# A change to a kernel

A Trainium2 kernel in raw Bass. Each change is traced through the code before it is run; then its result is given, and at the end why.

## The inputs

From the reference program:

~~~python
D_MODEL = 1024
BATCH = 1
SEQ = 256
DEPTH = 2
N_EVEN = (DEPTH + 1) // 2
N_ODD = DEPTH // 2
HEAD_DIM = 64
N_HEADS = D_MODEL // HEAD_DIM
N_KV_HEADS = 4
GROUP = N_HEADS // N_KV_HEADS
Q_WIDTH = N_HEADS * HEAD_DIM
KV_WIDTH = N_KV_HEADS * HEAD_DIM
QKV_WIDTH = Q_WIDTH + 2 * KV_WIDTH
WINDOW = 128
BLOCK = 128
NEG_INF = -1e30
POOL_WINDOWS = (2, 4, 8, 16)
N_POOL_GROUPS = len(POOL_WINDOWS)
POOL_GROUP_DIM = D_MODEL // N_POOL_GROUPS
D_FF = 2816
N_EXPERTS = 8
TOP_K = 2
D_FF_EXPERT = 3584
RMS_EPS = 1e-5
kernel_name = "hybrid_swa_sink_alibi_pool_moe_trunk"
_drawn_inputs = setup_inputs
def setup_inputs(seed: int = 0) -> dict:
    key = jax.random.key(seed)
    ks = jax.random.split(key, 24)
    f32 = jnp.float32
    nrm = lambda k, shape, scale: jax.random.normal(k, shape, f32) * scale
    gain = lambda k, shape: 1.0 + 0.05 * jax.random.normal(k, shape, f32)
    return {
        "x": jax.random.normal(ks[0], (BATCH, SEQ, D_MODEL), f32),
        "attn_norm": gain(ks[1], (N_EVEN, D_MODEL)),
        "attn_w_qkv": nrm(ks[2], (N_EVEN, D_MODEL, QKV_WIDTH), D_MODEL ** -0.5),
        "attn_sinks": nrm(ks[3], (N_EVEN, N_HEADS), 0.5),
        "attn_w_o": nrm(ks[4], (N_EVEN, Q_WIDTH, D_MODEL), Q_WIDTH ** -0.5),
        "ffn_norm": gain(ks[5], (N_EVEN, D_MODEL)),
        "ffn_w_gate": nrm(ks[6], (N_EVEN, D_MODEL, D_FF), D_MODEL ** -0.5),
        "ffn_w_up": nrm(ks[7], (N_EVEN, D_MODEL, D_FF), D_MODEL ** -0.5),
        "ffn_w_down": nrm(ks[8], (N_EVEN, D_FF, D_MODEL), D_FF ** -0.5),
        "pool_norm": gain(ks[9], (N_ODD, D_MODEL)),
        "pool_w": nrm(ks[10], (N_ODD, N_POOL_GROUPS, POOL_GROUP_DIM, POOL_GROUP_DIM), POOL_GROUP_DIM ** -0.5),
        "pool_scale": gain(ks[11], (N_ODD, D_MODEL)),
        "moe_norm": gain(ks[12], (N_ODD, D_MODEL)),
        "moe_w_router": nrm(ks[13], (N_ODD, D_MODEL, N_EXPERTS), D_MODEL ** -0.5),
        "moe_w_gate": nrm(ks[14], (N_ODD, N_EXPERTS, D_MODEL, D_FF_EXPERT), D_MODEL ** -0.5),
        "moe_w_up": nrm(ks[15], (N_ODD, N_EXPERTS, D_MODEL, D_FF_EXPERT), D_MODEL ** -0.5),
        "moe_w_down": nrm(ks[16], (N_ODD, N_EXPERTS, D_FF_EXPERT, D_MODEL), D_FF_EXPERT ** -0.5),
        "final_norm": gain(ks[17], (D_MODEL,)),
    }
def setup_inputs(seed=0):
    import zlib
    import numpy as np
    out = dict(_drawn_inputs(seed))
    spreads = {}
    factors = {}
    for name, (base, spread) in spreads.items():
        noise = np.random.default_rng([zlib.crc32(name.encode()), seed]).standard_normal(out[name].shape)
        drawn = base * np.exp(spread * noise) if base else spread * noise
        out[name] = __import__('jax').numpy.asarray(drawn.astype(out[name].dtype))
    for name, factor in factors.items():
        out[name] = (out[name] * factor).astype(out[name].dtype)
    return out
~~~

## The kernel

This version passes the check below. Parts that the changes do not touch are left out, as marked.

~~~python
from contextlib import ExitStack
import concourse.bass as bass
from concourse import mybir
F32 = mybir.dt.float32
I32 = mybir.dt.int32
U32 = mybir.dt.uint32
ALU = mybir.AluOpType
ACT = mybir.ActivationFunctionType
AX_X = mybir.AxisListType.X
P = 128
BANK = 512
D, S, T = 1024, 256, 2
KD = D // P
# ... lines 14 to 16 left out
NE, FE = 8, 3584
# ... lines 18 to 22 left out
FFN_TILES = (6, 6, 5, 5)
NFT = sum(FFN_TILES)
FH = FE // 2
FJ = FH // 4
NI = FH // P
ID = NI // 2
BASE, EXT = 64, 32
CAP = BASE + EXT
ROUNDS = -(-S // CAP)
NIT = ROUNDS * NE
C_QKV, C_WO, C_FFN = 0, 3, 5
# ... lines 34 to 44 left out
class Steps:
    def __init__(self, eng, sem):
        self.eng, self.sem, self.n, self.loop = eng, sem, 0, 0
    def step(self, ins):
        ins.then_inc(self.sem, 1)
        self.n += 1
    def wait(self):
        self.eng.wait_ge(self.sem, self.n + self.loop)
    def link(self, ins):
        self.step(ins)
        self.wait()
def trunk_kernel(nc, x, attn_norm, attn_w_qkv, attn_sinks, attn_w_o, ffn_norm, ffn_w_gate, ffn_w_up,
                 ffn_w_down, pool_norm, pool_w, pool_scale, moe_norm, moe_w_router, moe_w_gate,
                 moe_w_up, moe_w_down, final_norm, out):
    with ExitStack() as ctx:
        def sb(name, shape, dt=F32):
            return ctx.enter_context(nc.sbuf_tensor(name, shape, dt))
        def sem(name):
            return ctx.enter_context(nc.semaphore(name))
        bank = [ctx.enter_context(nc.psum_tensor(f"bank{i}", [P, BANK], F32)) for i in range(8)]
        ring = [sb(f"ring{i}", [P, SLOT]) for i in range(SLOTS)]
        xres = sb("xres", [P, T, D])
        nrm = sb("nrm", [P, T, D])
        hT = sb("hT", [P, KD, S])
        arena = sb("arena", [P, 11264])
        ident = sb("ident", [P, P])
        upper = sb("upper", [P, P])
        ones = sb("ones", [P, P])
# ... lines 73 to 75 left out
        final_b = sb("final_b", [P, D])
        sinks_b = sb("sinks_b", [P, NH])
        router = sb("router", [P, KD, NE])
        dist = sb("dist", [P, 2 * P])
        band = sb("band", [P, 4, S + P])
        iota_i = sb("iota_i", [P, 2 * P], I32)
        iota_f = sb("iota_f", [P, 2 * P])
        slot_id = sb("slot_id", [P, 2 * P])
# ... lines 84 to 86 left out
        std = sb("std", [P, T])
        rstd = sb("rstd", [P, T])
        def view(at, *shape):
            n = 1
            for d in shape:
                n *= d
            v = arena[:, at:at + n]
            if len(shape) == 2:
                v = v.rearrange("p (a b) -> p a b", a=shape[0])
            elif len(shape) == 3:
                v = v.rearrange("p (a b c) -> p a b c", a=shape[0], b=shape[1])
            elif len(shape) == 4:
                v = v.rearrange("p (a b c d) -> p a b c d", a=shape[0], b=shape[1], c=shape[2])
            return v
# ... lines 101 to 108 left out
        poolT = view(0, KD, S)
        xg = view(0, KD, CAP)
        hid = view(768, FH)
        hidx = view(768 + FH, FH)
        hg = view(768 + 2 * FH, NI, P)
        hgx = view(768 + 3 * FH, NI, BASE)
# ... lines 115 to 122 stand in the diff
        dispw = sb("dispw", [P, T, 2 * P])
        negm = sb("negm", [P, 2, 8])
        rsum = sb("rsum", [P, 2, 8])
        esink = sb("esink", [P, 2, 8])
        rden = sb("rden", [P, 2, 8])
        lg = sb("lg", [P, T, NE])
        top = sb("top", [P, T, 8])
        topi = sb("topi", [P, T, 8], U32)
        gate2 = sb("gate2", [P, T, 4])
        pick = sb("pick", [P, T, 2, NE])
        mask = sb("mask", [P, T, NE])
        comb = sb("comb", [P, T, NIT + 1])
        slot = sb("slot", [P, T, NIT + 1])
        cnt = sb("cnt", [P, NE])
        flagf = sb("flagf", [P, NIT + 4])
        flags = sb("flags", [P, NIT + 4], I32)
        OVER, LAST = NIT + 2, NIT + 3
# ... lines 140 to 144 left out
        dve_step = sem("dve_step")
# ... lines 146 to 157 left out
        std_ready = sem("std_ready")
        nrm_ready = sem("nrm_ready")
        x_ready = sem("x_ready")
        tr_done = sem("tr_done")
        hT_ready = sem("hT_ready")
# ... lines 163 to 175 left out
        gu_done = sem("gu_done")
        silu_ready = sem("silu_ready")
        a_ready = sem("a_ready")
        down0_done = sem("down0_done")
        pooled = sem("pooled")
        poolT_ready = sem("poolT_ready")
        mix_done = sem("mix_done")
        logits_done = sem("logits_done")
        mask_ready = sem("mask_ready")
        gap_ready = sem("gap_ready")
        rank_done = sem("rank_done")
        flags_ready = sem("flags_ready")
        disp_ready = sem("disp_ready")
        dispw_ready = sem("dispw_ready")
        gather_done = sem("gather_done")
# ... lines 191 to 204 left out
        down_done = sem("down_done")
        downx_done = sem("downx_done")
        y_ready = sem("y_ready")
        yx_ready = sem("yx_ready")
        ctr_done = sem("ctr_done")
        sc_ready = sem("sc_ready")
        scat_done = sem("scat_done")
# ... lines 212 to 217 stand in the diff
        wo = attn_w_o[0].rearrange("(m b i p) n -> m b p i n", m=2, b=2, i=4)
        wg0 = ffn_w_gate[0].rearrange("(k p) n -> p k n", p=P)
        wu0 = ffn_w_up[0].rearrange("(k p) n -> p k n", p=P)
        wd0 = ffn_w_down[0].rearrange("(k p) n -> p k n", p=P)
        pw = pool_w[0].rearrange("g (k p) n -> p (g k) n", p=P)
        stream = []
# ... lines 224 to 244 left out
        tiles = [sum(FFN_TILES[:j + 1]) for j in range(4)]
# ... lines 246 to 255 left out
        def _(sp):
            xt = x[0].rearrange("(t p) d -> t p d", p=P)
            sp.dma_start(xres[:, 0, :], xt[0]).then_inc(x_in[0], 16)
# ... lines 259 to 261 left out
            sp.dma_start(xres[:, 1, :], xt[1]).then_inc(x_in[1], 16)
            for n, parts in enumerate(stream):
                if n == 2:
                    for dst, src, w in ((sinks_b, attn_sinks[0:1, :], NH), (scale_b, pool_scale[0:1, :], D),
                                        (final_b, final_norm.rearrange("(a d) -> a d", a=1), D)):
                        sp.dma_start(dst[:, :], src.broadcast_to([P, w])).then_inc(bcast_in, 16)
                    sp.dma_start(router[:, :, :],
                                 moe_w_router[0].rearrange("(k p) e -> p k e", p=P)).then_inc(bcast_in, 16)
                if n >= SLOTS:
                    sp.wait_ge(*read_by[n - SLOTS])
                for dst, src in parts:
                    sp.dma_start(dst, src).then_inc(full[n % SLOTS], 16)
            def load_expert(it, e, first=False):
                for c in range(PER_IT):
                    if c >= SLOTS:
                        b = c - SLOTS
                        sp.wait_ge(up_done if b % 2 else gate_done, 4 * it + b // 2 + 1)
                        sp.wait_ge(gux_done, 4 * it + b // 2 + 1)
                    elif first:
                        sp.wait_ge(*read_by[C_MOE - SLOTS + c])
                    else:
                        sp.wait_ge(down_done, 4 * it + c - 3)
                        sp.wait_ge(downx_done, 4 * it + c - 3)
                    s = moe_slot(c)
                    if c < 8:
# ... lines 287 to 290 left out
                        for h in range(2):
                            sp.dma_start(dst[:, :, h, :], w[:, :, h, c // 2, :]).then_inc(full[s], 16)
                    else:
                        w = moe_w_down[0, bass.ds(e, 1)].rearrange("o (c i p) n -> (o p) c i n",
                                                                   p=P, i=ID)
                        sp.dma_start(cols(s, ID, D), w[:, c - 8]).then_inc(full[s], 16)
# ... lines 297 to 299 left out
            sp.wait_ge(flags_ready, 1)
            over = sp.value_load(flags[0:1, OVER:OVER + 1], min_val=0, max_val=1)
            with sp.If(over > 0):
                for r in range(1, ROUNDS):
                    with sp.Fori(0, NE, 1) as e:
                        load_expert(e + r * NE, e)
# ... lines 306 to 314 stand in the diff
            own = Steps(pool, pool_step)
            def select(t, pattern, base, mult, op, fill):
                own.link(nc.gpsimd.affine_select(out=t, in_=t, compare_op=op, fill=fill, base=base,
                                                 pattern=pattern, channel_multiplier=mult))
            own.step(nc.gpsimd.memset(eps_t[:, :], EPS))
            own.link(nc.gpsimd.memset(ident[:, :], 0.0))
# ... lines 321 to 324 left out
            own.link(nc.gpsimd.tensor_copy(dist[:, :], iota_i[:, :]))
            select(dist[:, :], [[-1, 2 * P]], P, 1, ALU.is_ge, FAR)
            select(dist[:, :], [[1, 2 * P]], -1, -1, ALU.is_ge, FAR)
            nc.gpsimd.memset(cnt[:, :], 0.0).then_inc(dist_ready, 1)
            own.step(nc.gpsimd.memset(ones[:, :], 1.0))
            own.link(nc.gpsimd.memset(upper[:, :], 1.0))
# ... lines 331 to 341 stand in the diff
                b0 = band[:, g, 0:S]
                b1 = band[:, g, S:S + P]
                for b, n in ((b0, S), (b1, P)):
                    select(b, [[1, n]], 0, -1, ALU.is_ge, 0.0)
                    select(b, [[-1, n]], w - 1, 1, ALU.is_ge, 0.0)
# ... lines 347 to 354 stand in the diff
        @block.scalar
        def _(act):
            own = Steps(act, act_step)
            def preload(func):
                own.wait()
                own.step(nc.scalar.activation(warm[:, :], eps_t[:, :], func))
            act.wait_ge(ident_ready, 1)
            own.step(nc.scalar.activation(warm[:, :], eps_t[:, :], ACT.Sqrt))
            def norm(q, t):
                if q == 0:
                    act.wait_ge(x_in[t], 16)
                else:
                    act.wait_ge(x_ready, T * (q - 1) + t + 1)
                own.link(nc.scalar.activation(nrm[:, t, :], xres[:, t, :], ACT.Square,
                                              accum_out=ssq[:, t:t + 1]))
                nc.scalar.activation(std[:, t:t + 1], ssq[:, t:t + 1], ACT.Sqrt, bias=eps_t[:, 0:1],
                                     scale=1.0 / D).then_inc(std_ready, 1)
            for t in range(T):
                norm(0, t)
            def queries(m):
                for i in (2 * m, 2 * m + 1):
                    act.wait_ge(qkv_done, i + 3)
                    nc.scalar.activation(qT[:, 2 * i:2 * i + 2, :],
                                         bank[4 + i][:, :].rearrange("p (a s) -> p a s", a=2),
                                         ACT.Copy, scale=HD ** -0.5).then_inc(q_ready, 1)
# ... lines 380 to 389 left out
            def keep_pT(u):
                if u >= 1:
                    act.wait_ge(pv_done, u)
                for bt, b, kt in batches_of(u):
                    act.wait_ge(pt_done, bt + 1)
                    nc.scalar.activation(pT[:, b, kt, :, :],
                                         bank[4 + bt % 2][:, :].rearrange("p (i q) -> p i q", i=4),
                                         ACT.Copy).then_inc(pt_ready, 1)
            def keep_o(u, m, n):
                act.wait_ge(pv_done, u + 1)
                nc.scalar.activation(oT[:, 4 * m:4 * m + 4, n * P:n * P + P],
                                     bank[6 + u % 2][:, :].rearrange("p (i q) -> p i q", i=4),
                                     ACT.Copy).then_inc(o_ready, 1)
# ... lines 403 to 414 left out
            for u in range(NFT):
                act.wait_ge(gu_done, u + 1)
                if u >= 2:
                    act.wait_ge(a_ready, u - 1)
                nc.scalar.activation(silu0[:, u % 2, :], bank[u % 4][:, 0:S], ACT.Silu).then_inc(silu_ready, 1)
# ... lines 420 to 428 left out
            def expert(it):
                ext = act.value_load(flags[0:1, bass.ds(it + 1, 1)], min_val=0, max_val=1)
                for j in range(4):
# ... lines 432 to 442 left out
                    with act.Else():
                        act.sem_inc(silx_ready, 1)
                for b in (0, 2):
                    act.wait_ge(htr_done, 4 * it + b + 1)
                    i, n = 4 * b, min(4, NI - 4 * b)
                    nc.scalar.activation(hg[:, i:i + n, :],
                                         bank[HTR_BANK[b]][:, 0:n * P].rearrange("p (i s) -> p i s", i=n),
                                         ACT.Copy).then_inc(hgA_ready, 1)
                with act.If(ext > 0):
                    act.wait_ge(hxtr_done, 2 * it + 1)
                    nc.scalar.activation(hgx[:, 0:7, :],
                                         bank[6][:, 0:7 * 64].rearrange("p (i s) -> p i s", i=7),
# ... lines 455 to 465 stand in the diff
            with act.If(over > 0):
                with act.Fori(NE, NIT, 1) as it:
                    expert(it)
            with act.Else():
                pass
# ... lines 471 to 485 stand in the diff
            def keep_hT(t, gi, banks, first):
                for kh in range(2):
                    n = 2 * t + kh
                    dve.wait_ge(tr_done, first + n + 1)
                    gained(hT[:, 4 * kh:4 * kh + 4, t * P:t * P + P],
                           bank[banks + n][:, :].rearrange("p (k s) -> p k s", k=4),
                           gi + 4 * kh, 4).then_inc(hT_ready, 1)
            def add_x(t, banks, wait, value):
                dve.wait_ge(wait, value)
                for h in range(2):
                    xs = xres[:, t, h * BANK:h * BANK + BANK]
                    ins = nc.vector.tensor_tensor(xs, bank[banks + 2 * t + h][:, :], xs, ALU.add)
                    if h == 0:
                        own.step(ins)
                    else:
                        own.wait()
                        ins.then_inc(x_ready, 1)
# ... lines 503 to 505 left out
            nc.vector.tensor_copy(gains[:, :], bank[7][:, 0:4 * KD]).then_inc(gains_ready, 1)
# ... lines 507 to 519 left out
            own.wait()
            nc.vector.reciprocal(band[:, :, 0:S], band[:, :, 0:S]).then_inc(band_counts, 1)
            dve.wait_ge(dist_ready, 1)
            def scores(u, m, n):
# ... lines 524 to 528 left out
                for h in range(8):
                    slope = 2.0 ** (-8.0 * (8 * m + h + 1) / NH)
                    ins = nc.vector.scalar_tensor_tensor(
# ... lines 532 to 538 left out
                own.wait()
# ... lines 540 to 544 left out
                nc.vector.tensor_tensor(es, sk, nm, ALU.add).then_inc(negm_ready, 1)
            def normalise(u, n):
# ... lines 547 to 553 left out
                nc.vector.tensor_tensor(pr, pr, r, ALU.mult).then_inc(prob_ready, 1)
            for u in (0, 2):
                scores(u, *UNITS[u])
                scores(u + 1, *UNITS[u + 1])
                normalise(u, UNITS[u][1])
                normalise(u + 1, UNITS[u + 1][1])
# ... lines 560 to 566 stand in the diff
                nc.vector.tensor_tensor(aT[:, u, :], bank[u % 4][:, S:2 * S], silu0[:, u % 2, :],
                                        ALU.mult).then_inc(a_ready, 1)
            dve.wait_ge(full[ready_at[C_POOL][0]], ready_at[C_POOL][1])
            maps = stream[C_POOL][0][0].rearrange("p (g k) c -> p g k c", k=2)
            for k in range(2):
                own.step(nc.vector.tensor_tensor(maps[:, :, k, :], maps[:, :, k, :],
# ... lines 573 to 609 stand in the diff
                for t in range(T):
                    ins = nc.vector.tensor_scalar(disp[:, t, :], iota_f[:, 0:CAP],
                                                  slot[:, t, bass.ds(it, 1)], None, ALU.is_equal)
                    if t == 0:
                        ins.then_inc(disp_part, 1)
# ... lines 615 to 631 stand in the diff
            own.link(nc.vector.tensor_scalar(gate2[:, :, 2], gate2[:, :, 1], 1.0, None, ALU.add))
            own.link(nc.vector.reciprocal(gate2[:, :, 2], gate2[:, :, 2]))
            own.link(nc.vector.tensor_tensor(gate2[:, :, 3], gate2[:, :, 1], gate2[:, :, 2], ALU.mult))
            for t in range(T):
                own.link(nc.vector.tensor_scalar(comb[:, t, 0:NE], pick[:, t, 0, :], gate2[:, t, 2:3],
                                                 None, ALU.mult))
                own.link(nc.vector.scalar_tensor_tensor(
                    out=comb[:, t, 0:NE], in0=pick[:, t, 1, :], scalar=gate2[:, t, 3:4],
                    in1=comb[:, t, 0:NE], op0=ALU.mult, op1=ALU.add))
            for r in range(1, ROUNDS):
# ... lines 642 to 648 stand in the diff
            own.link(nc.vector.reduce_max(flagf[:, OVER:OVER + 1], cnt[:, :], axis=AX_X))
            own.link(nc.vector.tensor_scalar(flagf[:, OVER:OVER + 1], flagf[:, OVER:OVER + 1],
                                             float(CAP), None, ALU.is_gt))
# ... lines 652 to 655 left out
            def expert(it):
                ext = dve.value_load(flags[0:1, bass.ds(it + 1, 1)], min_val=0, max_val=1)
                dve.wait_ge(ctr_done, it)
                for t in range(T):
                    nc.vector.tensor_scalar(dispw[:, t, :], slot_id[:, :], slot[:, t, bass.ds(it, 1)],
                                            comb[:, t, bass.ds(it, 1)], ALU.is_equal,
                                            ALU.mult).then_inc(dispw_ready, 1)
                dve.wait_ge(xadd_done, 4 * it)
                for j in range(4):
# ... lines 665 to 667 left out
                    nc.vector.tensor_tensor(hid[:, js], bank[2 * (j % 2) + 1][:, 0:FJ], sil[:, j % 2, :],
                                            ALU.mult).then_inc(hid_ready, 1)
                    with dve.If(ext > 0):
                        dve.wait_ge(silx_ready, 4 * it + j + 1)
                        nc.vector.tensor_tensor(hidx[0:64, js], bank[4 + j % 2][0:64, 0:FJ],
                                                silx[0:64, j % 2, :], ALU.mult).then_inc(hidx_ready, 1)
                    with dve.Else():
                        dve.sem_inc(hidx_ready, 1)
# ... lines 676 to 682 stand in the diff
                    i, n = 4 * b, min(4, NI - 4 * b)
                    dve.wait_ge(htr_done, 4 * it + b + 1)
# ... lines 685 to 687 left out
                with dve.If(ext > 0):
                    dve.wait_ge(hxtr_done, 2 * it + 2)
                    nc.vector.tensor_copy(hgx[:, 7:14, :],
# ... lines 691 to 728 stand in the diff
                            c = (4 * kh + k) * P
                            last = nc.tensor.transpose(bank[banks + 2 * t + kh][:, k * P:k * P + P],
                                                       nrm[:, t, c:c + P], ident[:, :])
                        last.then_inc(tr_done, 1)
            pe.wait_ge(ident_ready, 1)
            pe.wait_ge(rows_in, 64)
            nc.tensor.transpose(bank[7][:, 0:4 * KD], gain_rows[:, :],
                                ident[0:4 * KD, 0:4 * KD]).then_inc(gains_T, 1)
            transposes(0, 0)
            pe.wait_ge(hT_ready, 2 * T)
# ... lines 739 to 800 left out
            def project(m):
                pe.wait_ge(o_ready, 2 * m + 2)
                chunk_landed(C_WO + m)
# ... lines 804 to 809 stand in the diff
                                      stop=m == 1 and i == 3)
                    if m == 1 or t == 1:
# ... lines 812 to 820 left out
            pe.wait_ge(s_read, 4)
            project(0)
# ... lines 823 to 844 stand in the diff
                c = C_FFN + 8 + j
                chunk_landed(c)
                w = stream[c][0][0]
# ... lines 848 to 850 left out
                for t, f in order:
                    for h in range(2):
                        last = mm(bank[4 + 2 * t + h][:, :], aT[:, u + f, t * P:t * P + P],
                                  w[:, f, h * BANK:h * BANK + BANK], start=u + f == 0, stop=u + f == NFT - 1)
                    if j == 3 and f == n - 1 and t == 0:
# ... lines 856 to 896 stand in the diff
                for k in range(KD):
# ... lines 898 to 917 stand in the diff
                    c = 2 * j + up
                    pe.wait_ge(full[moe_slot(c)], moe_full(it, c))
# ... lines 920 to 926 stand in the diff
                            last = mm(bank[2 * (j % 2) + up][64 * h:64 * h + 64, 0:FJ], xg[:, k, 0:BASE],
                                      w[:, k, h, :], start=k == 0, stop=k == KD - 1)
                    last.then_inc(up_done if up else gate_done, 1)
                with pe.If(ext > 0):
# ... lines 931 to 941 left out
                with pe.Else():
                    pe.sem_inc(gux_done, 1)
            def expert(it):
                extp = pe.value_load(flags[0:1, bass.ds(it, 1)], min_val=0, max_val=1)
# ... lines 946 to 958 stand in the diff
                gather(it + 2)
                for b in range(4):
# ... lines 961 to 968 left out
                with pe.If(ext > 0):
                    for b in range(2):
                        for i in range(7):
                            c = (7 * b + i) * P
                            last = nc.tensor.transpose(bank[6 + b][:, i * 64:i * 64 + 64],
                                                       hidx[0:64, c:c + P], ident[0:64, 0:64])
                        last.then_inc(hxtr_done, 1)
                with pe.Else():
# ... lines 977 to 982 stand in the diff
                    w = cols(moe_slot(c), ID, D)
                    half, i0 = d // 2, (d % 2) * ID
                    for i in range(ID):
                        for h in range(2):
                            last = mm(bank[2][64 * h:64 * h + 64, :],
# ... lines 988 to 990 left out
                    last.then_inc(down_done, 1)
                    with pe.If(ext > 0):
                        pe.wait_ge(hgxA_ready, it + 1)
                        pe.wait_ge(hgxV_ready, it + 1)
# ... lines 995 to 1022 stand in the diff
            with pe.Fori(0, NE, 1) as it:
                expert(it)
            over = pe.value_load(flags[0:1, OVER:OVER + 1], min_val=0, max_val=1)
            with pe.If(over > 0):
                with pe.Fori(NE, NIT, 1) as it:
# ... lines 1028 to 1048 left out
~~~

## The check

Each version is built for the chip and then run in the instruction-level simulator with its race detector on. The run must end, and the outputs must be finite and agree with the reference within bounds. A version can fail by a data race, a semaphore race, a deadlock, NaN or inf, wrong values, a read of memory that it has not written, or a refusal by the build. The simulator fills memory that was never written with NaN and refuses most reads of bytes that still belong to an earlier tile.

## Change 1, to the kernel above

~~~diff
--- before.py
+++ after.py
@@ -115,8 +115,7 @@
         at = 768 + 3 * FH + NI * BASE
         sil = view(at, 2, FJ)
         silx = view(at + 2 * FJ, 2, FJ)
-        y = view(at + 4 * FJ, BANK)
-        yx = view(at + 4 * FJ + BANK, BANK)
+        y = view(at + 4 * FJ, 2, BANK)
         sc = view(at + 4 * FJ + 2 * BANK, 4, P)
         assert at + 4 * FJ + 3 * BANK <= 11264
         disp = sb("disp", [P, T, CAP])
@@ -212,6 +211,9 @@
         xadd_done = sem("xadd_done")
         out_ready = sem("out_ready")
         out_sent = sem("out_sent")
+        rstd_ready = sem("rstd_ready")
+        def out_rows(t):
+            return hT[:, 4 * t:4 * t + 4, :].rearrange("p k s -> p (k s)")
         def cols(i, a, w):
             return ring[i][:, 0:a * w].rearrange("p (a w) -> p a w", a=a)
         wqkv = attn_w_qkv[0].rearrange("(k p) n -> p k n", p=P)
@@ -306,9 +308,8 @@
             with sp.Else():
                 pass
             for t in range(T):
-                sp.wait_ge(out_ready, t + 1)
-                sp.dma_start(out[0].rearrange("(t p) d -> t p d", p=P)[t],
-                             hT[:, 4 * t:4 * t + 4, :].rearrange("p k s -> p (k s)")).then_inc(out_sent, 16)
+                sp.wait_ge(out_ready, 2 * t + 2)
+                sp.dma_start(out[0].rearrange("(t p) d -> t p d", p=P)[t], out_rows(t)).then_inc(out_sent, 16)
             sp.wait_ge(out_sent, 16 * T)
         @block.gpsimd
         def _(pool):
@@ -331,11 +332,10 @@
             select(upper[:, :], [[1, P]], 0, -1, ALU.is_gt, 0.0)
             own.link(nc.gpsimd.iota(iota_i[:, :], pattern=[[1, 2 * P]], base=0, channel_multiplier=0))
             own.link(nc.gpsimd.tensor_copy(iota_f[:, :], iota_i[:, :]))
-            for b in range(2):
-                own.link(nc.gpsimd.tensor_copy(slot_id[:, BASE * b:BASE * b + BASE], iota_f[:, 0:BASE]))
-            for b in range(4):
-                own.link(nc.gpsimd.tensor_copy(slot_id[:, P + EXT * b:P + EXT * b + EXT],
-                                               iota_f[:, BASE:CAP]))
+            for b in (0, P + BASE):
+                own.link(nc.gpsimd.tensor_copy(slot_id[:, b:b + BASE], iota_f[:, 0:BASE]))
+            for b in range(BASE, P + BASE, EXT):
+                own.link(nc.gpsimd.tensor_copy(slot_id[:, b:b + EXT], iota_f[:, BASE:CAP]))
             nc.gpsimd.memset(flagf[:, :], 0.0).then_inc(const_ready, 1)
             pool.wait_ge(band_counts, 1)
             for g, w in enumerate(WINDOWS):
@@ -347,8 +347,7 @@
                     own.link(nc.gpsimd.tensor_tensor(b[:, 0:P], b[:, 0:P], ident[:, :], ALU.subtract))
             nc.gpsimd.memset(slot[:, :, NIT:NIT + 1], -1.0).then_inc(band_ready, 1)
             pool.wait_ge(x_ready, T)
-            own.step(nc.gpsimd.memset(y[:, :], 0.0))
-            own.step(nc.gpsimd.memset(yx[:, :], 0.0))
+            own.step(nc.gpsimd.memset(y[:, :, :], 0.0))
             own.step(nc.gpsimd.memset(comb[:, :, NIT:NIT + 1], 0.0))
             own.wait()
             nc.gpsimd.memset(sc[:, :, :], 0.0).then_inc(zeros_ready, 1)
@@ -455,11 +454,13 @@
                                          ACT.Copy).then_inc(hgxA_ready, 1)
                 with act.Else():
                     act.sem_inc(hgxA_ready, 1)
-                act.wait_ge(down_done, 4 * it + 4)
-                nc.scalar.activation(y[:, :], bank[2][:, :], ACT.Copy).then_inc(y_ready, 1)
                 act.wait_ge(ctr_done, it + 1)
                 nc.scalar.activation(sc[:, :, :], bank[4][:, :].rearrange("p (a q) -> p a q", a=4),
                                      ACT.Copy).then_inc(sc_ready, 1)
+                act.wait_ge(down_done, 4 * it + 4)
+                for h in range(2):
+                    hp = slice(64 * h, 64 * h + 64)
+                    nc.scalar.activation(y[hp, h, :], bank[2][hp, :], ACT.Copy).then_inc(y_ready, 1)
             with act.Fori(0, NE, 1) as it:
                 expert(it)
             over = act.value_load(flags[0:1, OVER:OVER + 1], min_val=0, max_val=1)
@@ -471,15 +472,17 @@
             preload(ACT.Sqrt)
             for t in range(T):
                 norm(4, t)
+                act.wait_ge(rstd_ready, t + 1)
+                nc.scalar.activation(out_rows(t)[:, BANK:D], out_rows(t)[:, BANK:D], ACT.Copy,
+                                     scale=rstd[:, t:t + 1]).then_inc(out_ready, 1)
         @block.vector
         def _(dve):
             own = Steps(dve, dve_step)
             def norm(q, t):
                 dve.wait_ge(std_ready, T * q + t + 1)
                 own.link(nc.vector.reciprocal(rstd[:, t:t + 1], std[:, t:t + 1]))
-                if q < 4:
-                    nc.vector.tensor_scalar(nrm[:, t, :], xres[:, t, :], rstd[:, t:t + 1], None,
-                                            ALU.mult).then_inc(nrm_ready, 1)
+                nc.vector.tensor_scalar(nrm[:, t, :], xres[:, t, :], rstd[:, t:t + 1], None,
+                                        ALU.mult).then_inc(nrm_ready, 1)
             def gained(dst, src, gi, n):
                 g = gains[:, gi:gi + n].rearrange("p (k o) -> p k o", o=1)
                 return nc.vector.tensor_tensor(dst, src, g.broadcast_to([P, n, dst.shape[2]]), ALU.mult)
@@ -560,7 +563,6 @@
             for t in range(T):
                 add_x(t, 0, proj_done, t + 2)
                 norm(1, t)
-            for t in range(T):
                 keep_hT(t, KD, 4, 2 * T)
             for u in range(NFT):
                 dve.wait_ge(silu_ready, u + 1)
@@ -573,37 +575,42 @@
                                                  scale_b[:, :].rearrange("p (g c) -> p g c", g=4), ALU.mult))
             own.wait()
             dve.sem_inc(pw_scaled, 1)
-            for t in range(T):
-                add_x(t, 4, down0_done, t + 4)
-                norm(2, t)
-            for g in range(4):
-                dve.wait_ge(pooled, g + 1)
-                gained(poolT[:, 2 * g:2 * g + 2, :], bank[g][:, :].rearrange("p (k s) -> p k s", k=2),
-                       2 * KD + 2 * g, 2).then_inc(poolT_ready, 1)
-            for t in range(T):
-                add_x(t, 4, mix_done, t + 1)
-                norm(3, t)
-            for t in range(T):
-                keep_hT(t, 3 * KD, 0, 4 * T)
-            dve.wait_ge(logits_done, 1)
+            def keep_poolT(t):
+                for kh in range(2):
+                    dve.wait_ge(pooled, 2 * t + kh + 1)
+                    gained(poolT[:, 4 * kh:4 * kh + 4, t * P:t * P + P],
+                           bank[2 * t + kh][:, :].rearrange("p (k s) -> p k s", k=4),
+                           2 * KD + 4 * kh, 4).then_inc(poolT_ready, 1)
+            add_x(0, 4, down0_done, 4)
+            norm(2, 0)
+            add_x(1, 4, down0_done, 5)
+            keep_poolT(0)
+            norm(2, 1)
+            keep_poolT(1)
+            add_x(0, 4, mix_done, 1)
+            norm(3, 0)
+            add_x(1, 4, mix_done, 2)
+            keep_hT(0, 3 * KD, 0, 4 * T)
+            norm(3, 1)
+            keep_hT(1, 3 * KD, 0, 4 * T)
             dve.wait_ge(band_ready, 1)
-            own.link(nc.vector.tensor_copy(lg[:, :, :], bank[4][:, 0:T * NE].rearrange("p (t e) -> p t e", t=T)))
-            for t in range(T):
+            cols8 = iota_f[:, 0:NE].rearrange("p (t e) -> p t e", t=1).broadcast_to([P, T, NE])
+            for t in range(T):
+                dve.wait_ge(logits_done, t + 1)
+                own.link(nc.vector.tensor_copy(lg[:, t, :], bank[4 + t][:, 0:NE]))
                 own.link(nc.vector.max(top[:, t, :], lg[:, t, :]))
                 own.link(nc.vector.max_index(topi[:, t, :], top[:, t, :], lg[:, t, :]))
-            cols8 = iota_f[:, 0:NE].rearrange("p (t e) -> p t e", t=1).broadcast_to([P, T, NE])
-            for j in range(2):
-                own.step(nc.vector.tensor_tensor(pick[:, :, j, :], cols8,
-                                                 topi[:, :, j:j + 1].broadcast_to([P, T, NE]), ALU.is_equal))
-            own.wait()
-            nc.vector.tensor_tensor(mask[:, :, :], pick[:, :, 0, :], pick[:, :, 1, :],
-                                    ALU.add).then_inc(mask_ready, 1)
+                own.link(nc.vector.tensor_tensor(
+                    pick[:, t, :, :], cols8,
+                    topi[:, t, 0:2].rearrange("p (j o) -> p j o", o=1).broadcast_to([P, T, NE]), ALU.is_equal))
+                nc.vector.tensor_tensor(mask[:, t, :], pick[:, t, 0, :], pick[:, t, 1, :],
+                                        ALU.add).then_inc(mask_ready, 1)
             nc.vector.tensor_tensor(gate2[:, :, 0], top[:, :, 1], top[:, :, 0],
                                     ALU.subtract).then_inc(gap_ready, 1)
-            dve.wait_ge(mask_ready, 1)
+            dve.wait_ge(mask_ready, 2)
             dve.wait_ge(rank_done, 1)
             own.link(nc.vector.scalar_tensor_tensor(
-                out=slot[:, :, 0:NE], in0=bank[5][:, 0:T * NE].rearrange("p (t e) -> p t e", t=T),
+                out=slot[:, :, 0:NE], in0=bank[0][:, 0:T * NE].rearrange("p (t e) -> p t e", t=T),
                 scalar=1000.0, in1=mask[:, :, :], op0=ALU.add, op1=ALU.mult))
             own.link(nc.vector.tensor_scalar(slot[:, :, 0:NE], slot[:, :, 0:NE], -1000.0, None, ALU.add))
             def dispatch(it):
@@ -615,17 +622,17 @@
                     else:
                         ins.then_inc(disp_ready, 1)
             def keep_xg(n):
-                dve.wait_ge(gather_done, n)
                 for h in range(2):
+                    dve.wait_ge(gather_done, 2 * n + h - 1)
                     ins = gained(xg[:, 4 * h:4 * h + 4, :],
                                  bank[6 + h][:, 0:4 * CAP].rearrange("p (k s) -> p k s", k=4),
                                  3 * KD + 4 * h, 4)
                     ins.then_inc(xg_ready, 1)
-            def scattered(n, t):
+            def scattered(n, t, banks=6):
                 dve.wait_ge(scat_done, n * T + t + 1)
                 for h in range(2):
                     hs = slice(h * BANK, h * BANK + BANK)
-                    nc.vector.tensor_tensor(xres[:, t, hs], bank[6 + h][:, :], xres[:, t, hs],
+                    nc.vector.tensor_tensor(xres[:, t, hs], bank[banks + h][:, :], xres[:, t, hs],
                                             ALU.add).then_inc(xadd_done, 1)
             dispatch(0)
             dve.wait_ge(egate_ready, 1)
@@ -642,7 +649,8 @@
                 own.step(nc.vector.tensor_copy(comb[:, :, r * NE:r * NE + NE], comb[:, :, 0:NE]))
                 own.step(nc.vector.tensor_scalar(slot[:, :, r * NE:r * NE + NE], slot[:, :, 0:NE],
                                                  float(CAP * r), None, ALU.subtract))
-            own.link(nc.vector.tensor_copy(cnt[:, :], bank[5][:, T * NE:T * NE + NE]))
+            dve.wait_ge(rank_done, 2)
+            own.link(nc.vector.tensor_copy(cnt[:, :], bank[1][:, 0:NE]))
             for r in range(ROUNDS):
                 own.step(nc.vector.tensor_scalar(flagf[:, 1 + r * NE:1 + r * NE + NE], cnt[:, :],
                                                  float(CAP * r + BASE), None, ALU.is_gt))
@@ -676,7 +684,7 @@
                     if j < 2:
                         scattered(it, j)
                     if j == 1:
-                        dve.wait_ge(gather_done, it + 1)
+                        dve.wait_ge(gather_done, 2 * it + 2)
                         dispatch(it + 1)
                 keep_xg(it + 2)
                 for b in (1, 3):
@@ -691,38 +699,50 @@
                                           bank[7][:, 0:7 * 64].rearrange("p (i s) -> p i s", i=7)
                                           ).then_inc(hgxV_ready, 1)
                     dve.wait_ge(downx_done, 4 * it + 4)
-                    nc.vector.tensor_copy(yx[:, :], bank[3][:, :]).then_inc(yx_ready, 1)
+                    for h in range(2):
+                        hp = slice(64 - 64 * h, 128 - 64 * h)
+                        nc.vector.tensor_copy(y[hp, h, :], bank[3][hp, :]).then_inc(yx_ready, 1)
                 with dve.Else():
                     dve.sem_inc(hgxV_ready, 1)
-                    dve.sem_inc(yx_ready, 1)
-            def final(n):
-                dve.wait_ge(xadd_done, 4 * n)
-                for t in range(T):
-                    scattered(n, t)
-                    dve.wait_ge(xadd_done, 4 * n + 2 * t + 2)
-                    dve.sem_inc(x_ready, 1)
+                    dve.sem_inc(yx_ready, 2)
+            def final(n, t):
+                if t == 0:
+                    dve.wait_ge(xadd_done, 4 * n)
+                scattered(n, t, (6, 0)[t])
+                dve.wait_ge(xadd_done, 4 * n + 2 * t + 2)
+                dve.sem_inc(x_ready, 1)
             with dve.Fori(0, NE, 1) as it:
                 expert(it)
             over = dve.value_load(flags[0:1, OVER:OVER + 1], min_val=0, max_val=1)
             with dve.If(over > 0):
                 with dve.Fori(NE, NIT, 1) as it:
                     expert(it)
-                final(NIT)
+                final(NIT, 0)
             with dve.Else():
-                final(NE)
-            for t in range(T):
-                norm(4, t)
-                nc.vector.scalar_tensor_tensor(
-                    out=hT[:, 4 * t:4 * t + 4, :].rearrange("p k s -> p (k s)"), in0=xres[:, t, :],
-                    scalar=rstd[:, t:t + 1], in1=final_b[:, :], op0=ALU.mult,
-                    op1=ALU.mult).then_inc(out_ready, 1)
+                final(NE, 0)
+            dve.wait_ge(x_ready, 3 * T + 1)
+            own.step(nc.vector.tensor_tensor(out_rows(0), xres[:, 0, :], final_b[:, :], ALU.mult))
+            with dve.If(over > 0):
+                final(NIT, 1)
+            with dve.Else():
+                final(NE, 1)
+            dve.wait_ge(x_ready, 3 * T + 2)
+            for t in range(T):
+                if t == 1:
+                    own.step(nc.vector.tensor_tensor(out_rows(1), xres[:, 1, :], final_b[:, :], ALU.mult))
+                dve.wait_ge(std_ready, 4 * T + t + 1)
+                own.wait()
+                nc.vector.reciprocal(rstd[:, t:t + 1], std[:, t:t + 1]).then_inc(rstd_ready, 1)
+                dve.wait_ge(rstd_ready, t + 1)
+                nc.vector.tensor_scalar(out_rows(t)[:, 0:BANK], out_rows(t)[:, 0:BANK], rstd[:, t:t + 1],
+                                        None, ALU.mult).then_inc(out_ready, 1)
         @block.tensor
         def _(pe):
             mm = nc.tensor.matmul
             def chunk_landed(n):
                 pe.wait_ge(full[ready_at[n][0]], ready_at[n][1])
-            def transposes(q, banks):
-                for t in range(T):
+            def transposes(q, banks, ts=range(T)):
+                for t in ts:
                     pe.wait_ge(nrm_ready, T * q + t + 1)
                     for kh in range(2):
                         for k in range(4):
@@ -804,6 +824,8 @@
                 w = cols((C_WO + m) % SLOTS, 4, D)
                 for t in range(T):
                     for i in range(4):
+                        if m == 1 and t == 1 and i == 2:
+                            transposes(1, 4, (0,))
                         for h in range(2):
                             last = mm(bank[2 * t + h][:, :], oT[:, 4 * m + i, t * P:t * P + P],
                                       w[:, i, h * BANK:h * BANK + BANK], start=m == 0 and i == 0,
@@ -823,22 +845,34 @@
             values(2, *UNITS[2])
             values(3, *UNITS[3])
             project(1)
-            transposes(1, 4)
+            def unit(u, ts):
+                j = next(i for i in range(4) if u < tiles[i])
+                f = (u - tiles[j] + FFN_TILES[j]) * P
+                for half in range(2):
+                    w = stream[C_FFN + 2 * j + half][0][0]
+                    for k in range(KD):
+                        last = mm(bank[u % 4][:, half * S + ts.start:half * S + ts.stop], w[:, k, f:f + P],
+                                  hT[:, k, ts], start=k == 0, stop=k == KD - 1)
+                return last
+            chunk_landed(C_FFN)
+            chunk_landed(C_FFN + 1)
+            pe.wait_ge(x_ready, 1)
+            pe.wait_ge(hT_ready, 2 * T + 2)
+            for u in range(2):
+                if u == 1:
+                    transposes(1, 4, (1,))
+                unit(u, slice(0, P))
             pe.wait_ge(hT_ready, 4 * T)
-            u = 0
-            for j, n in enumerate(FFN_TILES):
-                c = C_FFN + 2 * j
-                chunk_landed(c)
-                chunk_landed(c + 1)
-                for f in range(n):
-                    if u >= 4:
-                        pe.wait_ge(a_ready, u - 3)
-                    for half, w in enumerate((stream[c][0][0], stream[c + 1][0][0])):
-                        for k in range(KD):
-                            last = mm(bank[u % 4][:, half * S:half * S + S], w[:, k, f * P:f * P + P],
-                                      hT[:, k, :], start=k == 0, stop=k == KD - 1)
-                    last.then_inc(gu_done, 1)
-                    u += 1
+            for u in range(2):
+                unit(u, slice(P, S)).then_inc(gu_done, 1)
+            for u in range(2, NFT):
+                if u in tiles:
+                    c = C_FFN + 2 * tiles.index(u) + 2
+                    chunk_landed(c)
+                    chunk_landed(c + 1)
+                if u >= 4:
+                    pe.wait_ge(a_ready, u - 3)
+                unit(u, slice(0, S)).then_inc(gu_done, 1)
             pe.wait_ge(a_ready, NFT)
             u = 0
             for j, n in enumerate(FFN_TILES):
@@ -856,41 +890,48 @@
                         last.then_inc(down0_done, 1)
                 last.then_inc(down0_done, 1)
                 u += n
-            pe.wait_ge(nrm_ready, 3 * T)
+            def pool_mix(t, src):
+                for kh in range(2):
+                    for k in range(4):
+                        c = 4 * kh + k
+                        b0 = S if src == 1 else t * P
+                        last = mm(bank[2 * t + kh][:, k * P:k * P + P], nrm[:, src, c * P:c * P + P],
+                                  band[:, c // 2, b0:b0 + P], start=src == 0 and k == 0,
+                                  stop=src == t and k == 3)
+                    if src == t:
+                        last.then_inc(pooled, 1)
+            pe.wait_ge(nrm_ready, 2 * T + 1)
             pe.wait_ge(band_ready, 1)
-            for g in range(4):
-                for k in range(2):
-                    c = (2 * g + k) * P
-                    mm(bank[g][:, k * S:k * S + S], nrm[:, 0, c:c + P], band[:, g, 0:S],
-                       start=True, stop=False)
-                    last = mm(bank[g][:, k * S + P:k * S + S], nrm[:, 1, c:c + P], band[:, g, S:S + P],
-                              start=False, stop=True)
-                last.then_inc(pooled, 1)
-            pe.wait_ge(poolT_ready, 4)
+            pool_mix(0, 0)
+            pool_mix(1, 0)
+            pe.wait_ge(nrm_ready, 2 * T + 2)
+            pool_mix(1, 1)
             pe.wait_ge(pw_scaled, 1)
             w = stream[C_POOL][0][0]
             for t in range(T):
+                pe.wait_ge(poolT_ready, 2 * t + 2)
                 for g in range(4):
                     for k in range(2):
                         last = mm(bank[4 + 2 * t + g // 2][:, (g % 2) * 2 * P:(g % 2 + 1) * 2 * P],
                                   poolT[:, 2 * g + k, t * P:t * P + P], w[:, 2 * g + k, :],
                                   start=k == 0, stop=k == 1)
                 last.then_inc(mix_done, 1)
-            transposes(3, 0)
             pe.wait_ge(bcast_in, 64)
             pe.wait_ge(const_ready, 1)
             for t in range(T):
+                transposes(3, 0, (t,))
                 pe.wait_ge(hT_ready, 4 * T + 2 * t + 2)
                 for k in range(KD):
-                    last = mm(bank[4][:, t * NE:t * NE + NE], hT[:, k, t * P:t * P + P], router[:, k, :],
+                    last = mm(bank[4 + t][:, 0:NE], hT[:, k, t * P:t * P + P], router[:, k, :],
                               start=k == 0, stop=k == KD - 1)
-            last.then_inc(logits_done, 1)
+                last.then_inc(logits_done, 1)
             pe.wait_ge(mask_ready, 1)
-            mm(bank[5][:, 0:NE], upper[:, :], mask[:, 0, :], start=True, stop=True)
-            mm(bank[5][:, NE:2 * NE], ones[:, :], mask[:, 0, :], start=True, stop=False)
-            mm(bank[5][:, NE:2 * NE], upper[:, :], mask[:, 1, :], start=False, stop=True)
-            mm(bank[5][:, 2 * NE:3 * NE], ones[:, :], mask[:, 0, :], start=True, stop=False)
-            mm(bank[5][:, 2 * NE:3 * NE], ones[:, :], mask[:, 1, :], start=False, stop=True).then_inc(rank_done, 1)
+            mm(bank[0][:, 0:NE], upper[:, :], mask[:, 0, :], start=True, stop=True)
+            mm(bank[0][:, NE:2 * NE], ones[:, :], mask[:, 0, :], start=True, stop=False)
+            pe.wait_ge(mask_ready, 2)
+            mm(bank[0][:, NE:2 * NE], upper[:, :], mask[:, 1, :], start=False, stop=True).then_inc(rank_done, 1)
+            mm(bank[1][:, 0:NE], ones[:, :], mask[:, 0, :], start=True, stop=False)
+            mm(bank[1][:, 0:NE], ones[:, :], mask[:, 1, :], start=False, stop=True).then_inc(rank_done, 1)
             def gather(n):
                 pe.wait_ge(disp_ready, n)
                 pe.wait_ge(disp_part, n)
@@ -898,20 +939,18 @@
                     for t in range(T):
                         last = mm(bank[6 + k // 4][:, (k % 4) * CAP:(k % 4) * CAP + CAP],
                                   nrm[:, t, k * P:k * P + P], disp[:, t, :], start=t == 0, stop=t == 1)
-                last.then_inc(gather_done, 1)
-            def scatter(ext, n, t):
+                    if k % 4 == 3:
+                        last.then_inc(gather_done, 1)
+            def scatter(ext, n, t, banks):
                 with pe.If(ext > 0):
                     for h in range(2):
-                        hp = slice(64 * h, 64 * h + 64)
-                        mm(bank[6 + h][:, :], sc[hp, t, :], y[hp, :], start=True, stop=False)
-                    for h in range(2):
-                        hp = slice(64 * h, 64 * h + 64)
-                        last = mm(bank[6 + h][:, :], sc[hp, T + t, :], yx[hp, :], start=False, stop=True)
+                        last = mm(bank[banks + h][:, :], sc[:, T * h + t, :], y[:, h, :], start=True, stop=True)
                     last.then_inc(scat_done, 1)
                 with pe.Else():
                     for h in range(2):
                         hp = slice(64 * h, 64 * h + 64)
-                        last = mm(bank[6 + h][:, :], sc[hp, t, :], y[hp, :], start=True, stop=True)
+                        last = mm(bank[banks + h][:, :], sc[hp, T * h + t, :], y[hp, h, :],
+                                  start=True, stop=True)
                     last.then_inc(scat_done, 1)
             def gate_up(it, j, ext):
                 for up in range(2):
@@ -920,7 +959,7 @@
                     if j >= 2:
                         pe.wait_ge(hid_ready if up else sil_ready, 4 * it + j - 1)
                     elif j == 1:
-                        pe.wait_ge(yx_ready if up else y_ready, it)
+                        pe.wait_ge(yx_ready if up else y_ready, 2 * it)
                     w = ring[moe_slot(c)][:, :].rearrange("p (k h c) -> p k h c", k=KD, h=2)
                     for k in range(KD):
                         for h in range(2):
@@ -946,13 +985,13 @@
                 ext = pe.value_load(flags[0:1, bass.ds(it + 1, 1)], min_val=0, max_val=1)
                 pe.wait_ge(xg_ready, 2 * it + 2)
                 gate_up(it, 0, ext)
-                pe.wait_ge(y_ready, it)
-                pe.wait_ge(yx_ready, it)
+                pe.wait_ge(y_ready, 2 * it)
+                pe.wait_ge(yx_ready, 2 * it)
                 pe.wait_ge(sc_ready, it)
-                scatter(extp, it, 0)
+                scatter(extp, it, 0, 6)
                 gate_up(it, 1, ext)
                 pe.wait_ge(xadd_done, 4 * it + 2)
-                scatter(extp, it, 1)
+                scatter(extp, it, 1, 6)
                 gate_up(it, 2, ext)
                 gate_up(it, 3, ext)
                 pe.wait_ge(xadd_done, 4 * it + 4)
@@ -977,6 +1016,12 @@
                     pe.sem_inc(hxtr_done, 2)
                 pe.wait_ge(hgA_ready, 2 * it + 2)
                 pe.wait_ge(hgV_ready, 2 * it + 2)
+                pe.wait_ge(dispw_ready, 2 * it + 2)
+                for a in range(2):
+                    for t in range(T):
+                        last = nc.tensor.transpose(bank[4][:, (2 * a + t) * P:(2 * a + t + 1) * P],
+                                                   dispw[:, t, a * P:a * P + P], ident[:, :])
+                last.then_inc(ctr_done, 1)
                 for d in range(4):
                     c = 8 + d
                     pe.wait_ge(full[moe_slot(c)], moe_full(it, c))
@@ -995,28 +1040,21 @@
                         for i in range(ID):
                             ii = i0 + i
                             for h in range(2):
-                                q = 64 * h + 32 * (ii % 2)
+                                q = 64 - 64 * h + 32 * (ii % 2)
                                 last = mm(bank[3][q:q + 32, :], hgx[:, ii, half * EXT:half * EXT + EXT],
                                           w[:, i, h * BANK:h * BANK + BANK],
                                           start=half == 0 and ii < 2, stop=half == 1 and ii >= NI - 2)
                         last.then_inc(downx_done, 1)
                     with pe.Else():
                         pe.sem_inc(downx_done, 1)
-                pe.wait_ge(dispw_ready, 2 * it + 2)
-                for a in range(2):
-                    for t in range(T):
-                        last = nc.tensor.transpose(bank[4][:, (2 * a + t) * P:(2 * a + t + 1) * P],
-                                                   dispw[:, t, a * P:a * P + P], ident[:, :])
-                last.then_inc(ctr_done, 1)
             def final(n):
                 ext = pe.value_load(flags[0:1, n:n + 1], min_val=0, max_val=1)
-                pe.wait_ge(y_ready, n)
-                pe.wait_ge(yx_ready, n)
                 pe.wait_ge(sc_ready, n)
+                pe.wait_ge(y_ready, 2 * n)
+                pe.wait_ge(yx_ready, 2 * n)
                 pe.wait_ge(xg_ready, 2 * n + 2)
-                scatter(ext, n, 0)
-                pe.wait_ge(xadd_done, 4 * n + 2)
-                scatter(ext, n, 1)
+                scatter(ext, n, 0, 6)
+                scatter(ext, n, 1, 0)
             gather(1)
             pe.wait_ge(flags_ready, 1)
             pe.wait_ge(zeros_ready, 1)
~~~

### Trace

1. Hunks in diff order.
- `y`/`yx` become one `y = view(.., 2, BANK)`; same floats.
- `rstd_ready` and `out_rows(t)` (over hT) are new; SP waits `out_ready, 2 * t + 2`.
- `slot_id` is laid out anew; Pool memsets all of `y`.
- ACT: sc copy first, then two `y` halves; at the end a scaled Copy over the upper half of `out_rows`.
- DVE: order in attention, FFN and pool tails; `keep_poolT`; router per t; rank from banks 0 and 1; `gather_done` two per gather; `y[hp, h]` from bank 3; split `final`.
- PE: `transposes(.., ts)`, `unit`, `pool_mix`, logits in banks 4 and 5, new scatter, earlier ctr transposes, final scatter into banks 0 and 1.

2. Slot layout. Base ids go to columns 0-63 and 192-255; ext ids to 64, 96, 128, 160. After the transposes, `sc[:, t]` has base rows 0-63 and ext rows 64-127; `sc[:, T + t]` is the reverse. `y[hp, h]` with hp=64h puts base h=0 in rows 0-63 and base h=1 in 64-127. Bank 3 rows are `q = 64 - 64 * h + 32 * (ii % 2)`: h=0 gives 64/96, h=1 gives 0/32, matching `slice(64 - 64 * h, 128 - 64 * h)`. The two ext copies are the even and odd ii sums, so K=128 adds both. Without ext only `sc[hp, T * h + t]` and `y[hp, h]` are read. Values agree.

3. FFN start. At m=1, t=1, i=2 PE waits `nrm_ready` 3, which needs `proj_done` 2. Does PE hold that back itself? No: `if m == 1 or t == 1` counts 1 (m=0), 2 (m=1, t=0), before this point. These transposes write banks 4, 5, whose readers fed `o_ready` 4. `unit(0/1, 0:P)` writes banks 0 and 1 after `pe.wait_ge(x_ready, 1)`; add_x raises x_ready only after `own.wait()` on its h=0 read. Transposes of t=1 need `nrm_ready` 4, hence `proj_done` 3, already issued. `hT_ready` 6 follows `tr_done` 5, 6. No cycle.

4. `unit` in the written bits: half 0 ends k=7 before half 1 starts, and the later `P:S` starts clear bits, not data, as the Trainium skill's PSUM page says. u=6, 12, 17 give chunks C_FFN+2, +4, +6. Banks 2 and 3 for u=2, 3 follow `hT_ready` 8, after add_x(1). Sound.

5. Pool. `pool_mix(0,0)` fills banks 0, 1 from band 0:128; (1,0) banks 2, 3 from 128:256; (1,1) adds band S. Only k=0 starts, clearing the whole bank; k=1..3 overwrite on clear bits, and src=1 then adds on set bits. `pooled` reaches 1, 2, 3, 4, as keep_poolT waits. Mix t=0 writes banks 4, 5 after `poolT_ready` 2; DVE read them in add_x(0) and had read 6, 7 in add_x(1) before that. poolT over arena is written only after `down0_done` 5, so old arena readers on PE are through. ACT's norm(3,0) Square over `nrm[:,0]` needs x_ready 5, after mix_done 1, after all pool_mix.

6. Router. Transposes t=0 reuse banks 0, 1 (poolT_ready 2), t=1 banks 2, 3 (4). Logits use banks 4, 5, whose add_x(0) readers are finished. `pick[:, t]` is [P,2,8], cols8 [P,2,8], the topi broadcast [P,2,8]. Bank 0 columns 0:8 and 8:16 are complete at `rank_done` 1; bank 1 at 2, with its DVE wait. gate_up j=0 overwrites banks 0, 1 only after `flags_ready`, which follows the cnt copy.

7. Expert loop. gather(1) gives `gather_done` 1, 2; keep_xg(1) waits 1, 2; at it=0 dispatch(1) waits 2, and keep_xg(2) waits 3, 4; at it=7, keep_xg(9) waits 17, 18. Bank 6 is read while PE writes bank 7, a different bank. `y_ready` and `yx_ready` step by 2, the Else by `sem_inc(yx_ready, 2)`; waits are `2 * it`. ACT overwrites y after `down_done 4*it+4`, behind the scatters in PE order. Moved ctr transposes write bank 4 after `hgA_ready`/`hgV_ready`; sc is overwritten after ctr_done, past both scatters. The guard of the next ext gate matmuls into bank 4 lies in lines 931 to 941, left out.

8. Final. PE writes banks 6, 7, then 0, 1, without an xadd wait. Banks 0, 1 held j=2 products and perhaps hidden transposes; `hgA_ready`/`hgV_ready` precede. DVE reads with `(6, 0)[t]`. For n=8: `xadd_done` 32, 34, 36; x_ready 7, 8.

9. Output end. DVE multiplies out_rows(0), waits `std_ready` 9, `own.wait()`, then writes rstd with `rstd_ready`; ACT waits on that, so its read of the upper half is ordered. Halves are disjoint. ACT reaches norm(4,1) after its t=0 Copy; DVE waits std_ready 10 only afterwards. No deadlock. A pointer scale on an activation is legal by the ScalarE page.

10. `out_ready` is incremented by two engines, and SP waits 2, then 4. Can DVE t=0 plus DVE t=1 meet 2 without ACT t=0? DVE t=1 needs std_ready 10, from an ACT Sqrt after the linked Square of t=1, queued behind ACT's t=0 Copy. The converse: ACT t=1 needs `rstd_ready` 2, issued after DVE's t=0 tensor_scalar and past an `own.wait()` on a later DVE step. So each count of 2 is the intended pair if completions on one engine keep order. ScalarE and VectorE are strict FIFO queues; the Trainium skill does not say that completion follows for these two, and issue order alone would not prove it. Printed waits elsewhere, such as `hid_ready, 4 * it + j - 1`, already count successive increments of one engine as ordered. The point stays open but leans sound.

11. Weighing: no value, bank or deadlock fault follows from the printed lines. The riskiest new access is SP's DMA of out_rows(0) on `out_ready` 2, held by `rstd_ready` and `std_ready` chaining the two engines. If anything fails it should be that semaphore, reported as a semaphore race. The forecast is a pass, with that reserve.

Verdict before the run: it passes the check (chance of passing: 66 in 100).

### Result

The version passed the check.

## Why change 1 passed

A near version failed with a data race:

~~~text
PsumBankConflict: PSUM bank conflict (core 0): PE WRITE(bank4) and the earlier DVE READ(bank4) both use PSUM bank 4, partitions 0-31, and nothing orders them: the earlier instruction is DVE instruction #141 and engine PE is only synchronized with DVE instructions through #140.
Prior Instruction I-1259 : DVE TensorCopy wait:S[logits_done]>=1 out=[dt.float32@lg_set:[[16, 128], [1, 8]]] in=[dt.float32@bank4_set:[[512, 128], [1, 8]]]  update:S[dve_step]++1
[cut]
~~~

From that version to this one (the hunks that bear on the fault; 2 others are left out):

~~~diff
--- before.py
+++ after.py
@@ -598,5 +598,5 @@
             for t in range(T):
                 dve.wait_ge(logits_done, t + 1)
-                own.link(nc.vector.tensor_copy(lg[:, t, :], bank[4][:, t * NE:t * NE + NE]))
+                own.link(nc.vector.tensor_copy(lg[:, t, :], bank[4 + t][:, 0:NE]))
                 own.link(nc.vector.max(top[:, t, :], lg[:, t, :]))
                 own.link(nc.vector.max_index(topi[:, t, :], top[:, t, :], lg[:, t, :]))
@@ -923,14 +923,14 @@
                 pe.wait_ge(hT_ready, 4 * T + 2 * t + 2)
                 for k in range(KD):
-                    last = mm(bank[4][:, t * NE:t * NE + NE], hT[:, k, t * P:t * P + P], router[:, k, :],
+                    last = mm(bank[4 + t][:, 0:NE], hT[:, k, t * P:t * P + P], router[:, k, :],
                               start=k == 0, stop=k == KD - 1)
                 last.then_inc(logits_done, 1)
             pe.wait_ge(mask_ready, 1)
-            mm(bank[5][:, 0:NE], upper[:, :], mask[:, 0, :], start=True, stop=True)
-            mm(bank[5][:, NE:2 * NE], ones[:, :], mask[:, 0, :], start=True, stop=False)
+            mm(bank[0][:, 0:NE], upper[:, :], mask[:, 0, :], start=True, stop=True)
+            mm(bank[0][:, NE:2 * NE], ones[:, :], mask[:, 0, :], start=True, stop=False)
             pe.wait_ge(mask_ready, 2)
-            mm(bank[5][:, NE:2 * NE], upper[:, :], mask[:, 1, :], start=False, stop=True).then_inc(rank_done, 1)
-            mm(bank[5][:, 2 * NE:3 * NE], ones[:, :], mask[:, 0, :], start=True, stop=False)
-            mm(bank[5][:, 2 * NE:3 * NE], ones[:, :], mask[:, 1, :], start=False, stop=True).then_inc(rank_done, 1)
+            mm(bank[0][:, NE:2 * NE], upper[:, :], mask[:, 1, :], start=False, stop=True).then_inc(rank_done, 1)
+            mm(bank[1][:, 0:NE], ones[:, :], mask[:, 0, :], start=True, stop=False)
+            mm(bank[1][:, 0:NE], ones[:, :], mask[:, 1, :], start=False, stop=True).then_inc(rank_done, 1)
             def gather(n):
                 pe.wait_ge(disp_ready, n)
~~~

The place where the near version broke is the router tail, where one logits group became two signalled steps. PE now fires `last.then_inc(logits_done, 1)` for each `t`, and DVE copies at `logits_done, t + 1`. DVE may therefore read token half 0 while PE is still computing half 1.

In the near version both halves lay in bank 4. The message names the DVE TensorCopy waiting `S[logits_done]>=1` on bank 4, and says PE is synchronized only through DVE #140, one short of it. The PE line is cut, but it is likely the t=1 logits matmul. PE's last wait before that, `hT_ready, 4 * T + 2 * t + 2` = 12, likely accounts for #140, since `keep_hT(1, ...)` precedes the copy.

Here `bank[4 + t][:, 0:NE]` puts half 1 in bank 5. The rule is on the Trainium skill's PSUM page: two engines must not touch one bank and quadrant together, disjoint columns included. The message applies the same rule.

The first rank matmuls follow only `mask_ready` 1, which does not order the DVE read of bank 5 for t=1. They now write bank 0, whose `keep_hT(0)` reader is covered by `hT_ready` 10. The group that runs on after `rank_done` 1 writes bank 1, apart from the bank that signal releases.

On a chip. No chip run of this version is shown, and a pass in the simulator leaves that open.

The trace in hindsight. The forecast was right. Step 6 decided it: it put logits in banks 4 and 5 and ranks in banks 0 and 1, and checked earlier readers. It did not say that the split keeps DVE's t=0 copy apart from PE's t=1 write.

Step 3 is false in "add_x raises x_ready only after `own.wait()` on its h=0 read". The h=1 `tensor_tensor` is issued before `own.wait()`, and x_ready fires on that instruction, so this wait does not gate it.

Step 10's doubt over `out_ready` counted by two engines is settled for the simulator only. Step 7 left the ext guard in bank 4 to unprinted lines; the run met no fault there.

To carry over. When one completion signal is split so that a consumer may start on the first part, check that the producer's next part writes another PSUM bank or quadrant than the one now being read, or first waits for that read; different columns of one bank are not enough.
